# Sliding-window attention block with gated output, residual and final RMS normalisation

A Trainium2 kernel in Tile, and a series of changes to it. Each change is traced through the code, then its result is given.

The kernel handles 4096 rows in 16 blocks of 256: it normalises `x`, projects to queries, keys, values and a gate, attends over a 128-row window with bias and sinks, then applies the output projection, residual and final norm. Operands are split into high and low float16 halves, and large products run either as plain 2×2 block products in the first blocks or as seven-product chains whose weight sums are prepared meanwhile and kept in `wq` or in DRAM tiles `wqs`, `wzs` and `wos`. Python code files the steps after the start-up under a slot and a phase in `work_of`, 25 slots per block with neighbouring blocks overlapping, and `emit` writes the steps out in that order. Tile supplies semaphores and slots from tagged pools; from slot `STATIC` on, the compute engines keep the written order. PSUM is shared as two `tp`, two `s`, one `o` and one each of `pa`, `pb` and `pc`.

## The inputs

The reference program's inputs, by name, type and shape:

~~~text
x: float32 [1, 4096, 1024]
t5_table: float32 [32, 16]
norm_g: float32 [1, 1024]
final_g: float32 [1024]
a_w_in: float32 [1, 1024, 2560]
a_sinks: float32 [1, 16]
a_w_out: float32 [1, 1024, 1024]
b_mu: float32 [0, 6, 1024]
b_w_in: float32 [0, 1024, 4096]
b_w0: float32 [0, 1024]
b_w1: float32 [0, 1024, 64]
b_w2: float32 [0, 64, 1024]
b_a0: float32 [0, 1024]
b_a1: float32 [0, 1024, 64]
b_a2: float32 [0, 64, 1024]
b_k_k: float32 [0, 1024]
b_k_a: float32 [0, 1024]
b_r_k: float32 [0, 16, 64]
b_lnx_w: float32 [0, 1024]
b_lnx_b: float32 [0, 1024]
b_w_out: float32 [0, 1024, 1024]
c_w_in: float32 [0, 1024, 3632]
c_cmp_pos_k: float32 [0, 32, 64]
c_cmp_k_w1: float32 [0, 2048, 128]
c_cmp_k_w2: float32 [0, 128, 64]
c_cmp_pos_v: float32 [0, 32, 64]
c_cmp_v_w1: float32 [0, 2048, 128]
c_cmp_v_w2: float32 [0, 128, 64]
c_w_out: float32 [0, 1024, 1024]
d_w_in: float32 [0, 1024, 2560]
d_conv_w: float32 [0, 4, 1280]
d_conv_b: float32 [0, 1280]
d_gate_a_w: float32 [0, 16, 80, 80]
d_gate_a_b: float32 [0, 1280]
d_gate_x_w: float32 [0, 16, 80, 80]
d_gate_x_b: float32 [0, 1280]
d_lambda: float32 [0, 1280]
d_w_out: float32 [0, 1280, 1024]
~~~

## The kernel

This version passes the check below.

~~~python
import math
from contextlib import ExitStack
import numpy as np
import concourse.bass as bass
import concourse.tile as tile
from concourse import mybir
from concourse._compat import with_exitstack
F32 = mybir.dt.float32
F16 = mybir.dt.float16
I32 = mybir.dt.int32
AF = mybir.ActivationFunctionType
OP = mybir.AluOpType
AX = mybir.AxisListType
T = 4096
D = 1024
H = 16
G = 4
HD = 64
P = 128
KC = D // P
TB = 256
NTB = T // TB
WIN = 128
BUCKETS = 32
MAX_DIST = 128
EPS = 1e-6
BIG = 1e34
SX = 2.0 ** 6
SW = 2.0 ** 6
SQ = 2.0 ** 4
SP = 2.0 ** 10
SY = 2.0 ** 2
SO = 2.0 ** 8
PROJ = SX * SW
SCORE = SQ * SQ * math.sqrt(HD)
YS = SY / (SQ * SP * 2.0 * PROJ)
def one_hot_buckets():
    exact = BUCKETS // 2
    hot = np.zeros((BUCKETS, 2 * WIN), np.float32)
    for y in range(2 * WIN):
        d = (WIN - 1 - y) % WIN
        b = d
        if d >= exact:
            b = exact + int(math.log(d / exact) / math.log(MAX_DIST / exact) * (BUCKETS - exact))
            b = min(b, BUCKETS - 1)
        hot[b, y] = 1.0
    return hot
@with_exitstack
def tile_swa_block(ctx, tc, x, xt, t5, norm_g, final_g, w_q, w_kv, w_z, sinks, w_out, hot, out):
    nc = tc.nc
    NQ, NKV = H * HD, G * HD
    const = ctx.enter_context(tc.tile_pool(name="const", bufs=1))
    work = ctx.enter_context(tc.tile_pool(name="work", bufs=1))
    start = ExitStack()
    ramp = start.enter_context(tc.tile_pool(name="ramp", bufs=1))
    pools = {}
    def open_attn():
        start.close()
        pools["attn"] = ctx.enter_context(tc.tile_pool(name="attn", bufs=1, reuse_waits="tile"))
    def atile(shape, dt, tag, bufs):
        return pools["attn"].tile(shape, dt, tag=tag, name=tag, bufs=bufs)
    psum = ctx.enter_context(tc.tile_pool(name="psum", bufs=1, space=bass.MemoryType.PSUM))
    dram = ctx.enter_context(tc.tile_pool(name="dram", bufs=1, space=bass.MemoryType.DRAM))
    def ps(tag, bufs=1, shape=(P, 512), dt=F32):
        return psum.tile(list(shape), dt, tag=tag, name=tag, bufs=bufs)
    gs = const.tile([P, KC], F32, name="gs")
    mhalf = const.tile([P, 1], F32, name="mhalf")
    nc.vector.memset(mhalf, -0.5)
    warm = const.tile([P, 1], F32, name="warm")
    nc.scalar.activation(warm, mhalf, AF.Square)
    xin, xf = {}, {}
    def load_xin(tb):
        xi = work.tile([P, 2, D], F32, tag="xin", name="xin", bufs=1)
        for t in range(2):
            xin[tb, t] = xi[:, t, :]
            r0 = tb * TB + t * P
            nc.sync.dma_start(xin[tb, t], x[r0:r0 + P, :])
    def load_xf(tb):
        for i in range(2):
            xf[tb, i] = work.tile([P, 4, TB], F32, tag="xf", name="xf", bufs=2)
            nc.sync.dma_start(xf[tb, i], xt[tb, :, 4 * i:4 * i + 4, :])
    def load_kv(kc):
        st = work.tile([P, 512], F32, tag=("q00", "q01", "q10", "q11", "z00", "z01", "z10", "z11")[kc], name="wst",
                       bufs=1)
        nc.sync.dma_start(st, w_kv[kc * P:(kc + 1) * P, :])
        return st
    load_xin(0)
    th = const.tile([BUCKETS, H], F32, name="th")
    nc.sync.dma_start(th, t5)
    hb = work.tile([BUCKETS, 2 * WIN], F32, tag="mc", name="hb", bufs=4)
    nc.sync.dma_start(hb, hot)
    load_xf(0)
    nc.scalar.dma_start(gs, norm_g.rearrange("(c p) -> p c", p=P))
    s1 = const.tile([P, H], F32, name="s1")
    nc.scalar.dma_start(s1, bass.AP(tensor=sinks.tensor, offset=sinks.offset, ap=[[0, P], [1, H]]))
    ORDER = (("11", "X"), ("s1", "Z"), ("s2", "X"), ("12", "W"), ("s3", "X"), ("s4", "Z"), ("22", "X"))
    LEFT = ("11", "s1", "s2", "12", "s3", "s4", "22")
    RIGHT = ("11", "t1", "t2", "21", "t3", "22", "t4")
    PLAIN = {"q": 2, "z": 3, "o": 3}
    BLOCKS = ("11", "12", "21", "22")
    STATIC = 90
    SUMS = {"q": 15, "z": 39, "o": 63}
    FIFTH = 5
    HOME = {"11": 0, "21": 1, "22": 2, "12": 3}
    wq = [const.tile([P, 4, 2, 512], F16, name=f"wq{n}") for n in range(4)]
    wkv = const.tile([P, KC, 2, 512], F16, name="wkv")
    wqs = {n: dram.tile([P, 4, 2, 512], F16, name=f"wqs{n}") for n in (1, 2, 4, 5, 6)}
    wzs = {n: dram.tile([P, 4, 2, 512], F16, name=f"wzs{n}") for n in set(LEFT) | set(BLOCKS)}
    wos = {n: dram.tile([P, 4, 2, 512], F16, name=f"wos{n}") for n in set(RIGHT) | set(BLOCKS)}
    def split(hi, lo, f, scale):
        nc.scalar.activation(hi, f, AF.Copy, scale=scale)
        nc.vector.scalar_tensor_tensor(lo, f, scale, hi, op0=OP.mult, op1=OP.subtract)
    def load_pair(w, c, st):
        for j in range(2):
            nc.sync.dma_start(st[:, j, :], w[(4 * j + c) * P:(4 * j + c + 1) * P, :])
        return st
    def factor(name, left, st):
        def blk(i, j):
            return st[:, j - 1, (i - 1) * 512:i * 512] if left else st[:, i - 1, (j - 1) * 512:j * 512]
        if name[0] not in "st":
            return blk(int(name[0]), int(name[1]))
        dst, l, r, op = {"s1": ((2, 1), (2, 1), (2, 2), OP.add), "s2": ((1, 1), (2, 1), (1, 1), OP.subtract),
                         "s3": ((2, 2), (2, 2), (1, 1), OP.subtract), "s4": ((1, 2), (1, 2), (1, 1), OP.subtract),
                         "t1": ((1, 2), (1, 2), (1, 1), OP.subtract), "t2": ((2, 2), (2, 2), (1, 2), OP.subtract),
                         "t3": ((1, 1), (2, 2), (1, 1), OP.subtract), "t4": ((2, 1), (2, 1), (2, 2), OP.subtract)}[name]
        nc.gpsimd.tensor_tensor(blk(*dst), blk(*l), blk(*r), op=op)
        return blk(*dst)
    def g_of(name, left, c):
        return gs[:, 4 * int(name[1]) - 4 + c:4 * int(name[1]) - 3 + c] if left else SO
    def to_dram(where, c, f, scale):
        w = work.tile([P, 2, 512], F16, tag="op", name="wsp", bufs=4)
        split(w[:, 0], w[:, 1], f, scale)
        nc.scalar.dma_start(where[:, c], w)
    def plain_q(name, c, st):
        w = wq[HOME[name]]
        split(w[:, c, 0], w[:, c, 1], factor(name, True, st), g_of(name, True, c))
    def plain_z(name, raw):
        w = work.tile([P, 4, 2, 512], F16, tag="ws", name="ws", bufs=4)
        for c in range(4):
            split(w[:, c, 0], w[:, c, 1], factor(name, True, raw[c]), g_of(name, True, c))
        WS["z", name] = w
        nc.scalar.dma_start(wzs[name], w)
    def plain_o(c):
        st = load_pair(w_out, c, atile([P, 2, D], F32, "r", 1))
        for name in BLOCKS:
            to_dram(wos[name], c, factor(name, False, st), SO)
    def sums(s, w, c, left, to):
        keep = []
        def load():
            keep.append(load_pair(w, c, work.tile([P, 2, D], F32, tag="stage", name="wst", bufs=1)))
        def scale(j):
            nc.scalar.activation(keep[0][:, j, :], keep[0][:, j, :], AF.Copy, scale=gs[:, 4 * j + c:4 * j + c + 1])
        at("load", s, load)
        if left:
            for j in range(2):
                at("high", s + 3, scale, j)
        for i, (n, name) in enumerate((n, name) for n, name in enumerate(LEFT if left else RIGHT) if name[0] in "st"):
            at("sum", s + 4 + i // 2, lambda name=name: keep.append(factor(name, left, keep[0])))
            at_split(s + 5 + i // 2, lambda n=n, name=name, i=i: to(s + 5 + i // 2, n, name, c, keep[1 + i]))
    def sum_to(s, where, c, f, scale):
        w = work.tile([P, 2, 512], F16, tag="wsp", name="wsp", bufs=3)
        nc.scalar.activation(w[:, 0], f, AF.Copy, scale=scale)
        at("turn", s + 1, lambda: nc.scalar.dma_start(where[:, c], w))
        return lambda: nc.vector.scalar_tensor_tensor(w[:, 1], f, scale, w[:, 0], op0=OP.mult, op1=OP.subtract)
    def sum_q(s, n, name, c, f):
        return sum_to(s, wqs[n], c, f, 1.0)
    def sum_z(s, n, name, c, f):
        return sum_to(s, wzs[name], c, f, 1.0)
    def sum_o(s, n, name, c, f):
        return sum_to(s, wos[name], c, f, SO)
    ji = work.tile([P, 512], I32, tag="mc", name="ji", bufs=4)[:, :P]
    nc.gpsimd.iota(ji, pattern=[[1, P]], base=0, channel_multiplier=-1)
    ident = const.tile([P, P], F32, name="ident")
    nc.vector.tensor_scalar(ident, ji, 0.0, None, op0=OP.is_equal)
    own_m = const.tile([P, P], F16, name="own_m")
    nc.vector.tensor_scalar(own_m, ji, 0.0, None, op0=OP.is_ge)
    ij = work.tile([P, 512], I32, tag="mc", name="ij", bufs=4)[:, :HD]
    for a in range(2):
        nc.gpsimd.iota(ij[a * HD:(a + 1) * HD], pattern=[[-1, HD]], base=0, channel_multiplier=1)
    sel = const.tile([P, HD], I32, name="sel")
    nc.vector.tensor_scalar(sel, ij, 0.0, None, op0=OP.is_ge)
    pre = work.tile([P, 4, P], F32, tag="xt4", name="pre", bufs=1)
    nc.vector.memset(pre[:, 0, HD:], -BIG)
    nc.vector.memset(pre[:, 1, :HD], 0.0)
    for r in range(2):
        nc.vector.tensor_scalar(pre[:, r, r * HD:(r + 1) * HD], ij, 0.0, -BIG, op0=OP.is_lt, op1=OP.mult)
    nc.vector.tensor_scalar(gs, gs, SW, None, op0=OP.mult)
    xs = {}
    sq = {}
    def x_square(tb, t):
        sq[tb, t] = work.tile([P, 1], F32, tag="rs", name="rs", bufs=2)
        nc.scalar.activation(xin[tb, t], xin[tb, t], AF.Square, accum_out=sq[tb, t])
    def power(s, scale, eps, tag):
        ms = work.tile([P, 1], F32, tag=tag + "ms", name="ms", bufs=2)
        nc.vector.tensor_scalar(ms, s, scale, eps, op0=OP.mult, op1=OP.add)
        rr = work.tile([P, 1], F32, tag=tag + "rr", name="rr", bufs=2)
        nc.gpsimd.tensor_tensor(rr, ms, mhalf, op=OP.pow)
        return rr
    def x_factor(tb):
        for t in range(2):
            xs[tb, t] = power(sq.pop((tb, t)), 1.0 / (D * SX * SX), EPS / (SX * SX), "x")
    rows = {}
    def x_row(tb):
        p = ps("tp", 2)[:, 0:TB]
        for t in range(2):
            nc.tensor.transpose(p[:, t * P:(t + 1) * P], xs[tb, t].to_broadcast([P, P]), ident)
        rows[tb] = p
    def x_scale(tb, i):
        f = xf[tb, i]
        nc.vector.tensor_tensor(f, f, rows[tb][:, None, :].to_broadcast([P, 4, TB]), op=OP.mult)
    XB, XS = {}, {}
    def x_split(tb, i):
        d = work.tile([P, 4, 2, TB], F16, tag=f"xb{i}", name="xb", bufs=1)
        nc.scalar.activation(d[:, :, 0, :], xf[tb, i], AF.Copy)
        XB[tb, i] = d
        return lambda: nc.vector.tensor_tensor(d[:, :, 1, :], xf[tb, i], d[:, :, 0, :], op=OP.subtract)
    def x_blk(tb, i, j):
        return xf[tb, i - 1][:, :, (j - 1) * P:j * P]
    SUM = {"t1": ((1, 2), (1, 2), (1, 1)), "t2": ((1, 2), (2, 2), (1, 2)),
           "t3": ((1, 1), (1, 2), (1, 1)), "t4": ((2, 1), (2, 1), (1, 2))}
    def x_sum(tb, n):
        dst, l, r = (x_blk(tb, *b) for b in SUM[n])
        nc.gpsimd.tensor_tensor(dst, l, r, op=OP.subtract)
    def x_sum_split(tb, n):
        s = x_blk(tb, *SUM[n][0])
        d = work.tile([P, 4, 2, P], F16, tag=f"x{n}", name="xs", bufs=1)
        nc.scalar.activation(d[:, :, 0, :], s, AF.Copy)
        XS[tb, n] = d
        return lambda: nc.vector.tensor_tensor(d[:, :, 1, :], s, d[:, :, 0, :], op=OP.subtract)
    PASSES = ((0, 0), (0, 1), (1, 0))
    def right_x(tb, name, kc, xi):
        if name[0] == "t":
            return XS[tb, name][:, kc, xi, :]
        i, t = int(name[0]) - 1, int(name[1]) - 1
        return XB[tb, i][:, kc, xi, t * P:(t + 1) * P]
    WS = {}
    def load_s(key, name, src):
        WS[key, name] = work.tile([P, 4, 2, 512], F16, tag="ws", name="ws", bufs=4)
        nc.sync.dma_start(WS[key, name], src)
    def stream(key, name):
        return lambda kc, wi: WS[key, name][:, kc, wi, :]
    def left_q(name):
        n = LEFT.index(name)
        return (lambda kc, wi: wq[n][:, kc, wi, :]) if n < len(wq) else stream("q", name)
    def load_fifth():
        w = work.tile([P, 4, 2, 512], F16, tag="stage", name="wq4", bufs=1)
        nc.sync.dma_start(w, wqs[4])
        wq.append(w)
    def left_q_plain(name):
        return lambda kc, wi: wq[HOME[name]][:, kc, wi, :]
    def left_z(name):
        return stream("z", name)
    def product_t(tb, left, right, p, place, fresh):
        for c in range(4):
            k = 0
            for kc in range(4):
                for wi, xi in PASSES:
                    nc.tensor.matmul(place(p, c), left(kc, wi)[:, c * P:(c + 1) * P], right_x(tb, right, kc, xi),
                                     start=fresh and c == 0 and k == 0, stop=c == 3 and k == 11,
                                     skip_group_check=not fresh)
                    k += 1
    def place_q(p, c):
        return p.rearrange("p (b s c i) -> p b c s i", b=2, s=2, c=2)[:, c // 2, c % 2]
    def place_z(p, c):
        return p[:, c * P:(c + 1) * P]
    def xx(tb, xi, kc):
        return XB[tb, kc // 4][:, kc % 4, xi, :]
    def proj_k(tb, gp, p):
        k = 0
        for kc in range(KC):
            for wi, xi in PASSES:
                nc.tensor.matmul(p[:, gp * TB:(gp + 1) * TB], wkv[:, kc, wi, gp * P:(gp + 1) * P], xx(tb, xi, kc),
                                 start=k == 0, stop=k == 23)
                k += 1
    Q, V, Z = {}, {}, {}
    K = const.tile([P, 2, 2, 2, P + TB], F16, name="K")
    nc.vector.memset(K[:, :, :, :, TB:], 0.0)
    def copy_m(p, scale):
        m = work.tile([P, 512], F32, tag="mc", name="mc", bufs=4)
        nc.scalar.activation(m, p, AF.Copy, scale=scale)
        return m
    def add_m(p, m):
        c = work.tile([P, 512], F32, tag="cc", name="cc", bufs=2)
        nc.vector.tensor_tensor(c, p, m, op=OP.add)
        return c
    def add_mm(a, b):
        c = work.tile([P, 512], F32, tag="cc", name="cc", bufs=2)
        nc.gpsimd.tensor_tensor(c, a, b, op=OP.add)
        return c
    def done_q(tb, gp, t, f):
        q = work.tile([P, 2, 512], F16, tag=f"q{gp}{t}", name="q", bufs=1)
        half = [slice(e * HD, (e + 1) * HD) for e in range(2)]
        for e in range(2):
            nc.scalar.activation(q[half[e], e], f[half[e]], AF.Copy, scale=SQ / PROJ)
        Q[tb, gp, t] = q
        def low():
            for e in range(2):
                nc.vector.scalar_tensor_tensor(q[half[1 - e], e], f[half[e]], SQ / PROJ, q[half[e], e], op0=OP.mult,
                                               op1=OP.subtract)
        return low
    def shift_k(tb):
        nc.vector.tensor_copy(K[:, :, :, :, 0:P], K[:, :, :, :, TB:])
    def evac_k(tb, p):
        pv = p.rearrange("p (g t) -> p g t", g=2)
        half = [slice(e * HD, (e + 1) * HD) for e in range(2)]
        for e in range(2):
            nc.scalar.activation(K[half[e], e, 0, :, P:], pv[half[e]], AF.Copy, scale=SQ / PROJ)
        for e in range(2):
            nc.vector.scalar_tensor_tensor(K[half[e], e, 1, :, P:], pv[half[e]], SQ / PROJ, K[half[e], e, 0, :, P:],
                                           op0=OP.mult, op1=OP.subtract)
        for e in range(2):
            nc.scalar.activation(K[half[1 - e], e, 0, :, P:], K[half[e], e, 0, :, P:], AF.Copy)
        def low():
            for e in range(2):
                nc.vector.tensor_copy(K[half[1 - e], e, 1, :, P:], K[half[e], e, 1, :, P:])
        return low
    def proj_v(tb, t, p):
        k = 0
        for kc in range(KC):
            for wi, xi in PASSES:
                nc.tensor.matmul(p[:, t * TB:(t + 1) * TB], xx(tb, xi, kc)[:, t * P:(t + 1) * P],
                                 wkv[:, kc, wi, NKV:], start=k == 0, stop=k == 23)
                k += 1
    VF, DV = {}, {}
    DF = {}
    def evac_v(tb, p):
        v = work.tile([P, 2, 2, NKV], F16, tag="v", name="v", bufs=2)
        V[tb] = v
        pv = p.rearrange("p (t f) -> p t f", t=2)
        f = work.tile([P, 2, NKV], F32, tag="vf", name="vf", bufs=2)
        VF[tb] = f
        nc.scalar.activation(f, pv, AF.Copy, scale=SQ / PROJ)
        nc.scalar.activation(v[:, :, 0, :], pv, AF.Copy, scale=SQ / PROJ)
        return lambda: nc.vector.tensor_tensor(v[:, :, 1, :], f, v[:, :, 0, :], op=OP.subtract)
    def diff_v(tb):
        f = VF[tb]
        d = work.tile([P, 2, NKV], F32, tag="mc", name="df", bufs=4)
        if tb:
            nc.gpsimd.tensor_tensor(d[:, 0], f[:, 0], VF[tb - 1][:, 1], op=OP.subtract)
        else:
            nc.gpsimd.tensor_copy(d[:, 0], f[:, 0])
        nc.gpsimd.tensor_tensor(d[:, 1], f[:, 1], f[:, 0], op=OP.subtract)
        DF[tb] = d
    def split_dv(tb):
        d = DF.pop(tb)
        dv = work.tile([P, 2, 2, NKV], F16, tag="dv", name="dv", bufs=1)
        DV[tb] = dv
        nc.scalar.activation(dv[:, :, 0, :], d, AF.Copy)
        return lambda: nc.vector.tensor_tensor(dv[:, :, 1, :], d, dv[:, :, 0, :], op=OP.subtract)
    def done_z(tb, gp, t, f):
        z = work.tile([P, 512], F32, tag=f"z{gp}{t}", name="z", bufs=1)
        nc.scalar.activation(z, f, AF.Tanh, scale=0.5 / PROJ)
        Z[tb, gp, t] = z
        return lambda: nc.vector.scalar_tensor_tensor(z, z, 1.0, f, op0=OP.add, op1=OP.mult)
    bias = const.tile([P, H // 2, HD + P], F32, name="bias")
    sink = const.tile([P, G, 2, 2], F32, name="sink")
    gf = const.tile([P, D], F32, name="gf")
    def make_bias():
        pe = ps("tp", 2)
        nc.tensor.matmul(pe[:H, :2 * WIN], th, hb, start=True, stop=True)
        row = work.tile([H, 2 * WIN], F32, tag="cc", name="row", bufs=2)
        nc.vector.tensor_scalar(row, pe[:H, :2 * WIN], SCORE, None, op0=OP.mult)
        COPIES = 16
        scr = dram.tile([H, COPIES, 2 * WIN], F32, name="scr")
        nc.sync.dma_start(scr, row[:, None, :].to_broadcast([H, COPIES, 2 * WIN]))
        def spread():
            for e in range(2):
                for i in range(0, HD, COPIES):
                    src = bass.AP(tensor=scr.tensor, offset=scr.offset + e * COPIES * 2 * WIN + HD - 1 - i,
                                  ap=[[2 * WIN - 1, COPIES], [2 * COPIES * 2 * WIN, H // 2], [1, HD + P]])
                    nc.sync.dma_start(bias[e * HD + i:e * HD + i + COPIES], src)
        nc.sync.dma_start(gf, bass.AP(tensor=final_g.tensor, offset=final_g.offset, ap=[[0, P], [1, D]]))
        s4 = s1.rearrange("p (g c e) -> p g c e", g=G, c=2)
        for e in range(2):
            for r in range(2):
                nc.vector.tensor_scalar(sink[e * HD:(e + 1) * HD, :, r, :], s4[e * HD:(e + 1) * HD, :, :, e], -1.0,
                                        None, op0=OP.mult)
        return spread
    class Pair:
        def __init__(self, tb, gp, t):
            self.tb, self.gp, self.t = tb, gp, t
            self.first = tb == 0 and t == 0
            self.s, self.pt, self.pm, self.c = {}, {}, {}, None
        def scores(self, e):
            for r in range(2):
                self.half(e, r)
        def half(self, e, r):
            q = Q[self.tb, self.gp, self.t]
            s = ps("s", 2, (P, 2, 256))
            for hp in range(2):
                lhs = q[:, e, (2 * hp + r) * P:(2 * hp + r + 1) * P]
                for hl in range(2):
                    k = K[:, e, hl, self.gp]
                    if r == 0:
                        rhs = k[:, self.t * P:self.t * P + 3 * HD]
                    else:
                        a = k[:, self.t * P + 3 * HD:self.t * P + 4 * HD]
                        rhs = bass.AP(tensor=a.tensor, offset=a.offset, ap=[a.ap[0], [-HD, 3], [1, HD]])
                    nc.tensor.matmul(s[:, hp, 0:3 * HD], lhs, rhs, start=hl == 0, stop=hl == 1)
            self.s[e, r] = s
        def post(self, e):
            g = 2 * self.gp + e
            if not self.c:
                self.c = atile([P, 8, P + 1], F32, "c", 2)
                self.m = work.tile([P, 8], F32, tag="m", name="m", bufs=3)
                self.l = work.tile([P, 8], F32, tag="l", name="l", bufs=3)
                sk = sink[:, 2 * self.gp:2 * self.gp + 2].rearrange("p g r c -> p (g r c)")
                nc.gpsimd.tensor_copy(self.c[:, :, P], sk)
            for r in range(2):
                s = self.s.pop((e, r))
                dst, src = s[:, :, 0:HD], s[:, :, 2 * HD:3 * HD]
                if r:
                    dst, src = src, dst
                nc.vector.copy_predicated(dst, sel[:, None, :].to_broadcast([P, 2, HD]), src)
                for hp in range(2):
                    u = 4 * e + 2 * r + hp
                    b = bias[:, 2 * g + hp, (1 - r) * HD:(1 - r) * HD + P]
                    sv = s[:, hp, r * HD:r * HD + P]
                    cu = self.c[:, u, :P]
                    if self.first:
                        nc.vector.tensor_tensor(cu, sv, b, op=OP.add)
                        sv, b = cu, pre[:, r, :]
                    nc.vector.tensor_tensor_reduce(out=cu, in0=sv, in1=b, scale=-1.0 / SCORE,
                                                   scalar=sink[:, g, r, hp:hp + 1], op0=OP.add, op1=OP.min,
                                                   accum_out=self.m[:, u:u + 1])
        def exps(self, e):
            for u in range(4 * e, 4 * e + 4):
                cu = self.c[:, u, :]
                nc.scalar.activation(cu, cu, AF.Exp, bias=self.m[:, u:u + 1], scale=-1.0,
                                     accum_out=self.l[:, u:u + 1])
        def normalise(self, e):
            rl = work.tile([P, 4], F32, tag="rl", name="rl", bufs=3)
            nc.vector.reciprocal(rl, self.l[:, 4 * e:4 * e + 4])
            cu = [self.c[:, 4 * e + u, :P] for u in range(4)]
            for u in (0, 2):
                nc.vector.tensor_scalar(cu[u], cu[u], rl[:, u:u + 1], None, op0=OP.mult)
            def odd():
                for u in (1, 3):
                    nc.scalar.activation(cu[u], cu[u], AF.Copy, scale=rl[:, u:u + 1])
            return odd
        def turn(self, e):
            p = ps("tp", 2)
            pv = p.rearrange("p (h q) -> p h q", h=4)
            for u in range(4):
                r, hp = divmod(u, 2)
                nc.tensor.transpose(pv[:, 2 * hp:2 * hp + 2, r * HD:(r + 1) * HD], self.c[:, 4 * e + u, :P], ident)
            w = atile([P, 2, 512], F16, f"pt{e}", 1)
            m = atile([P, 2, 512], F16, f"pm{e}", 1)
            self.pt[e], self.pm[e] = w, m
            nc.scalar.activation(w[:, 0], p, AF.Copy, scale=SP)
            def low():
                nc.vector.scalar_tensor_tensor(w[:, 1], p, SP, w[:, 0], op0=OP.mult, op1=OP.subtract)
                nc.vector.tensor_tensor(m.rearrange("p l (h q) -> p (l h) q", h=4),
                                        w.rearrange("p l (h q) -> p (l h) q", h=4),
                                        own_m[:, None, :].to_broadcast([P, 8, P]), op=OP.mult)
            return low
        def values(self):
            o = ps("o")
            tb, t = self.tb, self.t
            if self.first:
                todo = [(self.pm, V[tb], 0)]
            else:
                todo = [(self.pt, V[tb] if t else V[tb - 1], 1 - t), (self.pm, DV[tb], t)]
            n = 3 * len(todo)
            k = 0
            for w, v, vt in todo:
                for vi, pi in PASSES:
                    for e in range(2):
                        g = 2 * self.gp + e
                        nc.tensor.matmul(o[e * HD:(e + 1) * HD, :], v[:, vt, vi, g * HD:(g + 1) * HD], w[e][:, pi],
                                         start=k == 0, stop=k == n - 1)
                    k += 1
            self.o = o
        def gate(self):
            y = atile([P, 512], F32, f"y{self.gp}{self.t}", 1)
            nc.vector.scalar_tensor_tensor(y, self.o, YS, Z[self.tb, self.gp, self.t], op0=OP.mult, op1=OP.mult)
            Y[self.tb, self.t, self.gp] = y
    Y = {}
    R = {}
    def load_r(tb):
        r = atile([P, 2, D], F32, "r", 1)
        for t in range(2):
            R[tb, t] = r[:, t, :]
            r0 = tb * TB + t * P
            nc.sync.dma_start(R[tb, t], x[r0:r0 + P, :])
    YO = {}
    YSUM = {"s1": ((1, 0), (1, 0), (1, 1), OP.add), "s2": ((1, 0), (1, 0), (0, 0), OP.subtract),
            "s4": ((0, 1), (0, 1), (1, 0), OP.subtract), "s3": ((1, 0), (1, 1), (1, 0), OP.subtract)}
    def sum_y(tb, name):
        dst, l, r, op = YSUM[name]
        nc.gpsimd.tensor_tensor(Y[(tb, *dst)], Y[(tb, *l)], Y[(tb, *r)], op=op)
    def split_y(tb, name):
        s = Y[(tb, *YSUM[name][0])] if name in YSUM else Y[tb, int(name[0]) - 1, int(name[1]) - 1]
        YO[name] = work.tile([P, 2, 512], F16, tag="op", name="yo", bufs=4)
        yo = YO[name]
        nc.scalar.activation(yo[:, 0], s, AF.Copy)
        return lambda: nc.vector.tensor_tensor(yo[:, 1], s, yo[:, 0], op=OP.subtract)
    def product_o(left, right, p, fresh):
        k = 0
        for c in range(4):
            for wi, yi in PASSES:
                nc.tensor.matmul(p, YO[left][:, yi, c * P:(c + 1) * P], right(c, wi), start=fresh and k == 0,
                                 stop=k == 11, skip_group_check=not fresh)
                k += 1
    def res(tb, t, eh):
        return R[tb, t][:, eh * 512:(eh + 1) * 512]
    CS = 1.0 / (SY * SO)
    def add_p(tb, t, eh, p):
        r = res(tb, t, eh)
        nc.vector.scalar_tensor_tensor(r, p, CS, r, op0=OP.mult, op1=OP.add)
    def add_c(tb, t, eh, m):
        r = res(tb, t, eh)
        nc.gpsimd.tensor_tensor(r, r, m, op=OP.add)
    def out_square(tb, t):
        junk = work.tile([P, D], F16, tag="op", name="junk", bufs=4)
        sq["o", tb, t] = work.tile([P, 1], F32, tag="ss", name="ss", bufs=2)
        nc.scalar.activation(junk, R[tb, t], AF.Square, accum_out=sq["o", tb, t])
    def out_factor(tb, t):
        R[tb, t, "rr"] = power(sq.pop(("o", tb, t)), 1.0 / D, EPS, "o")
    def out_store(tb, t):
        r = R[tb, t]
        nc.vector.scalar_tensor_tensor(r, r, R[tb, t, "rr"], gf, op0=OP.mult, op1=OP.mult)
        r0 = tb * TB + t * P
        nc.sync.dma_start(out[r0:r0 + P, :], r)
    SLOTS = 25
    total = SLOTS * (NTB + 1) + 30
    PHASES = ("bank", "attn", "sum", "norm", "turn", "high", "move", "low", "soft", "load", "main", "scores")
    work_of = [{n: [] for n in PHASES} for _ in range(total)]
    def at(phase, s, f, *a):
        work_of[s][phase].append(lambda: f(*a))
    def at_two(first, second, s, f, *a):
        rest = []
        at(first, s, lambda: rest.append(f(*a)))
        at(second, s, lambda: rest[0]())
    def at_split(s, f, *a):
        at_two("high", "low", s, f, *a)
    banks = {}
    def bank(key, name):
        banks[key] = ps(f"p{name}")
        return banks[key]
    def filler(slots, key, name, f, evac):
        at("main", slots[0], lambda: f(0, bank(key, name)))
        at("main", slots[1], lambda: f(1, banks[key]))
        at_two("bank", "low", slots[1] + 1, lambda: evac(banks[key]))
    def chain(slots, key, names, f, steps, last_low):
        def go(n):
            b = "XZW".index(ORDER[n][1])
            p = bank((key, b), names[b]) if n in (0, 1, 3) else banks[key, b]
            f(n, p)
        for n, s in enumerate(slots):
            at("main", s, go, n)
            def empty(n=n):
                return steps[n](banks[key, "XZW".index(ORDER[n][1])])
            if n == 6 and last_low:
                at_two("bank", "low", s + 1, empty)
            else:
                at("bank", s + 1, empty)
    def chain_t(S, tb, key, names, left, place, done):
        keep = {}
        k = key
        def copy(name):
            return lambda p: keep.update({name: copy_m(p, 1.0)})
        def add(name, m):
            return lambda p: keep.update({name: add_m(p, keep[m])})
        steps = [copy("m1"), copy("m5"), copy("u2"), add("11", "m1"), copy("u3"), add("12", "u2"),
                 lambda p: done(tb, 1, 0, p)]
        chain(S[k], (key, tb), names,
              lambda n, p: product_t(tb, left(LEFT[n]), RIGHT[n], p, place, n in (0, 1, 3)), steps, True)
        at("sum", S[k + "p22"], lambda: keep.update({"22": add_mm(keep["u3"], keep["m5"])}))
        for gp, t in ((0, 0), (0, 1), (1, 1)):
            at_split(S[f"{k}s{gp + 1}{t + 1}"], lambda gp=gp, t=t: done(tb, gp, t, keep[f"{gp + 1}{t + 1}"]))
    def plain(slots, key, names, f, done):
        for b, (i, j) in enumerate(((1, 1), (1, 2), (2, 1), (2, 2))):
            def go(k, b=b, i=i, j=j):
                if k == 1:
                    bank((key, b), names[b])
                f(i, j, k, banks[key, b], k == 1)
            for k in (1, 2):
                at("main", slots[2 * b + k - 1], go, k)
            def empty(b=b, i=i, j=j):
                return done(i - 1, j - 1, banks[key, b]) or (lambda: None)
            at_two("bank", "low", slots[2 * b + 1] + 1, empty)
    def plain_t(slots, tb, key, names, left, place, done):
        plain(slots, (key, tb), names,
              lambda i, j, k, p, fresh: product_t(tb, left(f"{i}{k}"), f"{k}{j}", p, place, fresh),
              lambda gp, t, p: done(tb, gp, t, p))
    STEADY = {
        "q": (0, 1, 3, 5, 6, 4, 9), "k": (7, 8), "v": (10, 12), "z": (11, 13, 14, 15, 17, 16, 20),
        "o": (43, 44, 46, 48, 49, 47, 52),
        "qplain": (0, 1, 2, 3, 4, 5, 6, 6), "zplain": (11, 13, 14, 15, 16, 17, 20, 20),
        "oplain": (43, 44, 46, 47, 48, 49, 50, 50),
        "qp22": 9, "qs11": 7, "qs12": 6, "qs22": 15, "vd": 14, "dv": 18,
        "zp22": 20, "zs11": 18, "zs12": 29, "zs22": 26,
        "op": (50, 48, 49, 55), "on": (52, 56), "om": (54, 58), "os": (58, 61), "res": 40,
        "ysum": {"s1": 41, "s2": 43, "s4": 44, "s3": 46},
        "ysplit": {"11": 40, "s1": 42, "12": 41, "s2": 44, "s4": 45, "s3": 47, "22": 49},
        "yplain": {"11": 40, "12": 41, "21": 44, "22": 45},
        "pairs": {(0, 0): (10, 11, 14, 20, 22, 12, 13, 17, 18, 20, 25, 27),
                  (1, 0): (16, 17, 21, 22, 27, 18, 21, 23, 24, 26, 29, 31),
                  (0, 1): (22, 23, 25, 26, 33, 24, 25, 28, 29, 32, 36, 38),
                  (1, 1): (26, 28, 30, 35, 37, 29, 30, 33, 35, 37, 39, 40)},
        "xload": 5, "xq": (11, 11), "xm": 12, "xr": 13, "xscale": (14, 14), "xsplit": (16, 19),
        "xsum": {"t1": 17, "t2": 22, "t3": 26, "t4": 27},
        "xsumsplit": {"t1": 19, "t2": 24, "t3": 29, "t4": 28},
    }
    SHORT = (0, 1, 2, 3, 5, 2, 3, 4, 5, 7, 8, 9)
    def moved(pairs, by):
        return {p: tuple(s + d for s in v) for (p, v), d in zip(pairs.items(), by)}
    FIRST = dict(STEADY, k=(0, 1), v=(2, 3), qplain=(4, 5, 6, 7, 8, 9, 10, 10), vd=5, dv=6,
                 zplain=(11, 12, 13, 14, 15, 16, 17, 17), xload=8, pairs=moved(STEADY["pairs"], (3, 2, 2, 1)))
    LAST = dict(STEADY, vd=13, dv=15, zs12=18, zp22=19, zs22=20,
                pairs={p: tuple(s + d for d in SHORT) for p, s in zip(STEADY["pairs"], (11, 14, 17, 20))},
                o=(31, 32, 33, 35, 36, 34, 37), op=(34, 35, 35, 37), on=(37, 38), om=(38, 39), os=(38, 39), res=32,
                ysum={"s1": 30, "s2": 31, "s4": 32, "s3": 33},
                ysplit={"11": 29, "s1": 30, "12": 31, "s2": 31, "s4": 32, "s3": 34, "22": 34})
    PLAIN_X = dict(xsplit=(21, 22), xsum={"t1": 22, "t2": 24, "t3": 26, "t4": 27},
                   xsumsplit={"t1": 23, "t2": 25, "t3": 29, "t4": 28})
    NEXT_TO_LAST = dict(STEADY, op=(49, 48, 47, 51), on=(50, 54), om=(51, 55), os=(52, 56))
    def block(tb):
        s0 = SLOTS * tb
        plan = {0: FIRST, NTB - 2: NEXT_TO_LAST, NTB - 1: LAST}.get(tb, STEADY)
        def there(v):
            if isinstance(v, dict):
                return {k: there(a) for k, a in v.items()}
            return tuple(s0 + s for s in v) if isinstance(v, tuple) else s0 + v
        isplain = {n: tb < m for n, m in PLAIN.items()}
        if isplain["z"]:
            plan = dict(plan, **PLAIN_X)
        S = {k: there(v) for k, v in plan.items()}
        if isplain["q"]:
            plain_t(S["qplain"], tb, "q", "cabc" if tb == 0 else "abca", left_q_plain, place_q, done_q)
        else:
            for n in range(4 if tb < FIFTH else 5, 7):
                at("load", S["q"][n] - 4, load_s, "q", LEFT[n], wqs[n])
            chain_t(S, tb, "q", "abc", left_q, place_q, done_q)
        at("attn", S["k"][1], shift_k, tb)
        filler(S["k"], ("k", tb), "a" if tb == 0 else "b", lambda a, p: proj_k(tb, a, p),
               lambda p: evac_k(tb, p))
        filler(S["v"], ("v", tb), "b" if tb == 0 else "c", lambda a, p: proj_v(tb, a, p), lambda p: evac_v(tb, p))
        at("sum", S["vd"], diff_v, tb)
        at_split(S["dv"], split_dv, tb)
        if isplain["z"]:
            slots = S["zplain"]
            for b, s in zip(BLOCKS, (slots[0] - 4, slots[0] - 3, slots[4] - 4, slots[5] - 4)):
                if tb:
                    at("load", s, load_s, "z", b, wzs[b])
            plain_t(slots, tb, "z", "abca" if tb == 0 else "baba", left_z, place_z, done_z)
        else:
            for n, s in enumerate(S["z"]):
                at("load", s - 4, load_s, "z", LEFT[n], wzs[LEFT[n]])
            chain_t(S, tb, "z", "bac", left_z, place_z, done_z)
        for (gp, t), (sc0, po0, ex0, no0, tu0, sc1, po1, ex1, no1, tu1, va, ga) in S["pairs"].items():
            pr = Pair(tb, gp, t)
            for e, (sc, po, ex, no, tu) in enumerate(((sc0, po0, ex0, no0, tu0), (sc1, po1, ex1, no1, tu1))):
                at("scores", sc, pr.scores, e)
                at("attn", po, pr.post, e)
                at("soft", ex, pr.exps, e)
                at_two("norm", "soft", no, pr.normalise, e)
                at_two("turn", "low", tu, pr.turn, e)
            at("attn", va, pr.values)
            at("attn", ga, pr.gate)
        if isplain["o"]:
            slots = S["oplain"]
            for n, (b, s) in enumerate(zip(("11", "21", "12", "22") * 2, slots)):
                at("load", s - 4, load_s, ("o", n), b, wos[b])
            for b, s in S["yplain"].items():
                at_split(s, split_y, tb, b)
            plain(slots, ("o", tb), "cbac" if tb + 1 < PLAIN["z"] else "cabc",
                  lambda i, j, k, p, fresh: product_o(f"{i}{k}", stream(("o", 4 * i + 2 * j + k - 7), f"{k}{j}"), p,
                                                      fresh),
                  lambda t, eh, p: add_p(tb, t, eh, p))
        else:
            for n, s in enumerate(S["o"]):
                at("load", s - 4, load_s, "o", RIGHT[n], wos[RIGHT[n]])
            for n, s in S["ysum"].items():
                at("sum", s, sum_y, tb, n)
            for n, s in S["ysplit"].items():
                at_split(s, split_y, tb, n)
            keep = {}
            def copy(name):
                return lambda p: keep.update({name: copy_m(p, CS)})
            steps = [copy(0), copy(1), copy(2), lambda p: add_p(tb, 0, 0, p), copy(3), lambda p: add_p(tb, 0, 1, p),
                     lambda p: add_p(tb, 1, 0, p)]
            chain(S["o"], ("o", tb), "cab", lambda n, p: product_o(LEFT[n], stream("o", RIGHT[n]), p, n in (0, 1, 3)),
                  steps, False)
            for i, (t, eh) in enumerate(((0, 0), (1, 1), (0, 1), (1, 1))):
                at("sum", S["op"][i], lambda i=i, t=t, eh=eh: add_c(tb, t, eh, keep[i]))
        at("load", S["res"], load_r, tb)
        for t in range(2):
            at("soft", S["on"][t], out_square, tb, t)
            at("attn", S["om"][t], out_factor, tb, t)
            at("move", S["os"][t], out_store, tb, t)
        if tb + 1 < NTB:
            at("load", S["xload"], load_xin, tb + 1)
            at("load", S["xload"], load_xf, tb + 1)
            for t in range(2):
                at("soft", S["xq"][t], x_square, tb + 1, t)
            at("attn", S["xm"], x_factor, tb + 1)
            at("attn", S["xr"], x_row, tb + 1)
            for i in range(2):
                at("move", S["xscale"][i], x_scale, tb + 1, i)
                at_split(S["xsplit"][i], x_split, tb + 1, i)
            if tb + 1 >= min(PLAIN["q"], PLAIN["z"]):
                for n in SUM:
                    at("sum", S["xsum"][n], x_sum, tb + 1, n)
                    at_split(S["xsumsplit"][n], x_sum_split, tb + 1, n)
    for tb in range(NTB):
        block(tb)
    spread_bias = make_bias()
    for t in range(2):
        x_square(0, t)
    x_factor(0)
    x_row(0)
    for i in range(2):
        x_scale(0, i)
    kv = [load_kv(kc) for kc in range(KC)]
    raw = {}
    for c in range(4):
        st = (work.tile([P, 2, D], F32, tag="ws", name="wst", bufs=4) if c < 3 else
              ramp.tile([P, 2, D], F32, tag="raw3", name="wst", bufs=1))
        raw["q", c] = load_pair(w_q, c, st)
    spread_bias()
    for c in range(3):
        raw["z", c] = load_pair(w_z, c, ramp.tile([P, 2, D], F32, tag=f"raw{c}", name="wst", bufs=1))
    for i in range(2):
        for kc in range(4 * i, 4 * i + 4):
            split(wkv[:, kc, 0], wkv[:, kc, 1], kv[kc], gs[:, kc:kc + 1])
        x_split(0, i)()
    for name in BLOCKS:
        for c in range(4):
            plain_q(name, c, raw["q", c])
    raw["z", 3] = load_pair(w_z, 3, ramp.tile([P, 2, D], F32, tag="raw3", name="wst", bufs=1))
    for n, name in enumerate(BLOCKS):
        at("move", (6, 7, 9, 11)[n], lambda name=name: plain_z(name, [raw["z", c] for c in range(4)]))
    work_of[12]["bank"].insert(0, open_attn)
    at("load", 12, lambda: nc.sync.dma_start(wqs[6], wq[HOME["22"]]))
    for c in range(4):
        at("move", (18, 22, 25, 28)[c], plain_o, c)
        sums(SUMS["q"] + 6 * c, w_q, c, True, sum_q)
        sums(SUMS["z"] + 6 * c, w_z, c, True, sum_z)
        sums(SUMS["o"] + 6 * c, w_out, c, False, sum_o)
    for n in (1, 2):
        at("load", SLOTS * PLAIN["q"] - 6 + n, lambda n=n: nc.sync.dma_start(wq[n], wqs[n]))
    at("load", SLOTS * FIFTH - 10, load_fifth)
    def emit(slots):
        for s in slots:
            for n in PHASES:
                for f in work_of[s][n]:
                    f()
    emit(range(STATIC))
    with tc.manual_schedule(engines={mybir.EngineType.PE, mybir.EngineType.Activation, mybir.EngineType.DVE,
                                     mybir.EngineType.Pool}):
        emit(range(STATIC, total))
def kernel(**inputs):
    import concourse.bacc as bacc
    from concourse.bass_utils import run_bass_kernel_spmd
    nc = bacc.Bacc("TRN2", target_bir_lowering=False, num_devices=1, dynamic_dma_scratch_size=1024)
    arrays, args = {}, []
    def give(name, a):
        a = np.ascontiguousarray(a)
        arrays[name] = a
        args.append(nc.dram_tensor(name, a.shape, mybir.dt.from_np(a.dtype), kind="ExternalInput").ap())
    def rows(a):
        return np.asarray(a, np.float32)
    x = rows(inputs["x"]).reshape(T, D)
    w = rows(inputs["a_w_in"]).reshape(D, -1)
    nq, nkv = H * HD, G * HD
    def heads(a):
        return a.reshape(D, 2, 2, H // G, HD).transpose(0, 1, 3, 2, 4).reshape(D, nq)
    give("in_x", x)
    give("in_xt", x.reshape(NTB, TB, KC, P).transpose(0, 3, 2, 1))
    for n in ("t5_table", "norm_g", "final_g"):
        give(f"in_{n}", rows(inputs[n]).reshape(-1) if n != "t5_table" else rows(inputs[n]))
    give("in_wq", heads(w[:, :nq]))
    give("in_wkv", w[:, nq:nq + 2 * nkv])
    give("in_wz", heads(w[:, nq + 2 * nkv:]))
    give("in_a_sinks", rows(inputs["a_sinks"]).reshape(H))
    give("in_wo", rows(inputs["a_w_out"]).reshape(2, 2, H // G, HD, D).transpose(0, 2, 1, 3, 4).reshape(nq, D))
    give("in_hot", one_hot_buckets())
    args.append(nc.dram_tensor("out_0", (T, D), F32, kind="ExternalOutput").ap())
    with tile.TileContext(nc, schedule_with_timeline_sim=True) as tc:
        tile_swa_block(tc, *args)
    r = run_bass_kernel_spmd(nc, [arrays], core_ids=[0])
    return np.asarray(r.results[0]["out_0"]).reshape(1, T, D)
~~~

## The check

Each version is built for the chip and then run in the instruction-level simulator with its race detector on. The run must end, and the outputs must be finite and agree with the reference within bounds. A version can fail by a data race (a PSUM bank conflict among them), a semaphore race, a deadlock, NaN or inf, wrong values, a read of memory that it has not written, or a refusal by the build. The simulator fills memory that was never written with NaN and refuses most reads of bytes that still belong to an earlier tile. Tile gives a tile its slot at its first write; tiles of one tag take their slots in the order in which the code first writes them, while other ready work may be reordered; a deadlock over slots is found when the kernel is built.

## Change 1, to the kernel above

~~~diff
--- before.py
+++ after.py
@@ -79,11 +79,13 @@
         for i in range(2):
             xf[tb, i] = work.tile([P, 4, TB], F32, tag="xf", name="xf", bufs=2)
             nc.sync.dma_start(xf[tb, i], xt[tb, :, 4 * i:4 * i + 4, :])
+    EARLY = 8
     def load_kv(kc):
         st = work.tile([P, 512], F32, tag=("q00", "q01", "q10", "q11", "z00", "z01", "z10", "z11")[kc], name="wst",
                        bufs=1)
         nc.sync.dma_start(st, w_kv[kc * P:(kc + 1) * P, :])
         return st
+    kv = [load_kv(kc) for kc in range(EARLY)]
     load_xin(0)
     th = const.tile([BUCKETS, H], F32, name="th")
     nc.sync.dma_start(th, t5)
~~~

The change adds an `EARLY` constant and loads all eight `w_kv` chunks into `kv` ahead of `load_xin(0)`, keeping the later line that loads them and rebinds `kv`. Two things are to be checked: whether each early tile of tags `q00` to `z11` gives up its single slot to the later tile of its tag, and whether the splits into `wkv` read tiles whose own DMA has landed.

Tags `q00` to `z11` have `bufs=1`, and `load_kv` makes one tile of 128 × 512 float32 in each, 2048 bytes per partition. An early tile has a single accessor, its own `nc.sync.dma_start(st, w_kv[kc * P:(kc + 1) * P, :])`, which waits for nothing. The later tile of the tag is first written by a second such DMA. The Trainium skill's page "DMA: Bandwidth & Descriptors" states that one queue does not order two DMAs, but here the slot changes hands only on release, and release waits for the early DMA's completion. That wait points backward in the code, so every tag gives up its slot without a circle.

The line `kv = [load_kv(kc) for kc in range(KC)]` replaces the list with eight new tiles, `KC` being 1024 / 128 = 8. It stands before the loop that calls `split(wkv[:, kc, 0], wkv[:, kc, 1], kv[kc], gs[:, kc:kc + 1])`. Each split therefore reads a later tile, fully covered by its own DMA, and Tile makes both reads wait for it. The early copies are read by nobody, so `wkv` receives the same values.

Verdict: it passes the check.

Result: the version passed the check.

## Change 2, to the kernel above

~~~diff
--- before.py
+++ after.py
@@ -158,12 +158,16 @@
             at("sum", s + 4 + i // 2, lambda name=name: keep.append(factor(name, left, keep[0])))
             at_split(s + 5 + i // 2, lambda n=n, name=name, i=i: to(s + 5 + i // 2, n, name, c, keep[1 + i]))
     def sum_to(s, where, c, f, scale):
-        w = work.tile([P, 2, 512], F16, tag="wsp", name="wsp", bufs=3)
+        w = work.tile([P, 2, 512], F16, tag="wsp", name="wsp", bufs=2)
         nc.scalar.activation(w[:, 0], f, AF.Copy, scale=scale)
         at("turn", s + 1, lambda: nc.scalar.dma_start(where[:, c], w))
         return lambda: nc.vector.scalar_tensor_tensor(w[:, 1], f, scale, w[:, 0], op0=OP.mult, op1=OP.subtract)
     def sum_q(s, n, name, c, f):
-        return sum_to(s, wqs[n], c, f, 1.0)
+        if n >= 4:
+            return sum_to(s, wqs[n], c, f, 1.0)
+        w = wq[n]
+        nc.scalar.activation(w[:, c, 0], f, AF.Copy)
+        return lambda: nc.vector.tensor_tensor(w[:, c, 1], f, w[:, c, 0], op=OP.subtract)
     def sum_z(s, n, name, c, f):
         return sum_to(s, wzs[name], c, f, 1.0)
     def sum_o(s, n, name, c, f):
~~~

The change cuts tag `wsp` to two buffers and makes `sum_q` split the `s1` and `s2` sums straight into `wq[1]` and `wq[2]` instead of storing them to `wqs`. Two things are to be checked: whether `wq[1]` and `wq[2]` keep their plain blocks until the last `left_q_plain` product reads them, and whether `wqs[1]` and `wqs[2]` are written before any DMA reads them.

`SUMS["q"]` is 15, and `sums` splits `s1` and `s2` at slot 15 + 6c + 5, that is 20, 26, 32 and 38. Block 1 is still plain: its `qplain` slots are 25 to 31, and `left_q_plain` reads `wq[1]` and `wq[2]` through `HOME` at 29, 30 and 31. Chunks 0 and 1 of both tiles have been replaced by sums at 20 and 26. That is a fault, but the numbers stay finite and would show only when the outputs are compared.

`wqs[n]` for n of 1 and 2 was filled by `nc.scalar.dma_start(where[:, c], w)` inside `sum_to`. `sum_q` now reaches `sum_to` only when `n >= 4`, so nothing writes these two DRAM tiles. The line `at("load", SLOTS * PLAIN["q"] - 6 + n, ...)` remains, and at slot 45 it issues `nc.sync.dma_start(wq[n], wqs[n])` for n = 1. All 128 × 4 × 2 × 512 = 524288 elements of that source were never written and hold NaN. This read comes before any output comparison, and it also overwrites the sums held in `wq[1]`.

Verdict: it produces NaN or inf.

Result: the version produced NaN or inf.

~~~text
NonfiniteError: wqs1_93 has 524288 nan elements, 100%
~~~

## Change 3, on top of change 1

~~~diff
--- before.py
+++ after.py
@@ -98,9 +98,9 @@
     ORDER = (("11", "X"), ("s1", "Z"), ("s2", "X"), ("12", "W"), ("s3", "X"), ("s4", "Z"), ("22", "X"))
     LEFT = ("11", "s1", "s2", "12", "s3", "s4", "22")
     RIGHT = ("11", "t1", "t2", "21", "t3", "22", "t4")
-    PLAIN = {"q": 2, "z": 3, "o": 3}
+    PLAIN = {"q": 2, "z": 3, "o": 2}
     BLOCKS = ("11", "12", "21", "22")
-    STATIC = 90
+    STATIC = 40
     SUMS = {"q": 15, "z": 39, "o": 63}
     FIFTH = 5
     HOME = {"11": 0, "21": 1, "22": 2, "12": 3}
@@ -160,12 +160,16 @@
             at("sum", s + 4 + i // 2, lambda name=name: keep.append(factor(name, left, keep[0])))
             at_split(s + 5 + i // 2, lambda n=n, name=name, i=i: to(s + 5 + i // 2, n, name, c, keep[1 + i]))
     def sum_to(s, where, c, f, scale):
-        w = work.tile([P, 2, 512], F16, tag="wsp", name="wsp", bufs=3)
+        w = work.tile([P, 2, 512], F16, tag="wsp", name="wsp", bufs=2)
         nc.scalar.activation(w[:, 0], f, AF.Copy, scale=scale)
         at("turn", s + 1, lambda: nc.scalar.dma_start(where[:, c], w))
         return lambda: nc.vector.scalar_tensor_tensor(w[:, 1], f, scale, w[:, 0], op0=OP.mult, op1=OP.subtract)
     def sum_q(s, n, name, c, f):
-        return sum_to(s, wqs[n], c, f, 1.0)
+        if n >= 4:
+            return sum_to(s, wqs[n], c, f, 1.0)
+        w = wq[n]
+        nc.scalar.activation(w[:, c, 0], f, AF.Copy)
+        return lambda: nc.vector.tensor_tensor(w[:, c, 1], f, w[:, c, 0], op=OP.subtract)
     def sum_z(s, n, name, c, f):
         return sum_to(s, wzs[name], c, f, 1.0)
     def sum_o(s, n, name, c, f):
@@ -345,7 +349,7 @@
         DF[tb] = d
     def split_dv(tb):
         d = DF.pop(tb)
-        dv = work.tile([P, 2, 2, NKV], F16, tag="dv", name="dv", bufs=1)
+        dv = work.tile([P, 2, 2, NKV], F16, tag="dv", name="dv", bufs=2)
         DV[tb] = dv
         nc.scalar.activation(dv[:, :, 0, :], d, AF.Copy)
         return lambda: nc.vector.tensor_tensor(dv[:, :, 1, :], d, dv[:, :, 0, :], op=OP.subtract)
@@ -715,7 +719,7 @@
     x_row(0)
     for i in range(2):
         x_scale(0, i)
-    kv = [load_kv(kc) for kc in range(KC)]
+    kv += [load_kv(kc) for kc in range(EARLY, KC)]
     raw = {}
     for c in range(4):
         st = (work.tile([P, 2, D], F32, tag="ws", name="wst", bufs=4) if c < 3 else
@@ -741,8 +745,6 @@
         sums(SUMS["q"] + 6 * c, w_q, c, True, sum_q)
         sums(SUMS["z"] + 6 * c, w_z, c, True, sum_z)
         sums(SUMS["o"] + 6 * c, w_out, c, False, sum_o)
-    for n in (1, 2):
-        at("load", SLOTS * PLAIN["q"] - 6 + n, lambda n=n: nc.sync.dma_start(wq[n], wqs[n]))
     at("load", SLOTS * FIFTH - 10, load_fifth)
     def emit(slots):
         for s in slots:
~~~

The change makes `sum_q` write `wq[1]` and `wq[2]` directly, drops their reload, lowers `PLAIN["o"]` and `STATIC`, resizes `wsp` and `dv`, and extends `kv` instead of reloading it. Two things are to be checked: whether the order fixed from slot 40 gives every tile, `wsp` included, its slot without deadlock, and whether `wq[1]` and `wq[2]` hold their plain blocks for every `left_q_plain` read.

From slot 40 the `wsp` tiles come from the `z` splits, starting at 44, and the `o` splits, starting at 68. Two tiles are written in phase `high` of one slot, and their DMAs go out in `turn` of the next, which `PHASES` puts ahead of that slot's `high`. Two buffers thus never face a third writer before both senders have been emitted, and each wait looks back to earlier code. `dv` only gains a buffer, and `kv +=` over `range(EARLY, KC)`, which is `range(8, 8)`, adds nothing. No circle arises there.

`sum_q` overwrites chunk c of `wq[1]` and `wq[2]` at slot 15 + 6c + 5: 20, 26, 32, 38. Block 0 finishes its plain query products at slot 10, but `PLAIN["q"]` is 2 and block 1 runs `qplain` at 25 to 31. Its left blocks `21` and `22`, `wq[1]` and `wq[2]` by `HOME`, are read at 29, 30 and 31. Tile makes those reads wait for the earlier writes, so chunks 0 and 1 hold `s1` and `s2`. Half the contraction for `gp` = 1 uses foreign weights: block 1's rows, 256 to 511, come out finite and wrong.

Verdict: it gives wrong values.

Result: the version gave wrong values.

~~~text
output 0 (1, 4096, 1024): relative error 2.102e-01 (under 2e-2 is asked for); farthest at (0, 493, 668): -2.7216379642486572 for 1.6179730892181396
~~~

## Change 4, to the kernel above

~~~diff
--- before.py
+++ after.py
@@ -478,7 +478,8 @@
     Y = {}
     R = {}
     def load_r(tb):
-        r = atile([P, 2, D], F32, "r", 1)
+        r = (atile([P, 2, D], F32, "r", 1) if tb < NTB - 1 else
+             work.tile([P, 2, D], F32, tag="xin", name="xin", bufs=1))
         for t in range(2):
             R[tb, t] = r[:, t, :]
             r0 = tb * TB + t * P
@@ -522,6 +523,30 @@
         nc.vector.scalar_tensor_tensor(r, r, R[tb, t, "rr"], gf, op0=OP.mult, op1=OP.mult)
         r0 = tb * TB + t * P
         nc.sync.dma_start(out[r0:r0 + P, :], r)
+    def end_half(tb, t, eh):
+        r = res(tb, t, eh)
+        junk = work.tile([P, 512], F16, tag="op", name="junk", bufs=4)
+        s = work.tile([P, 1], F32, tag="rs", name="es", bufs=2)
+        nc.scalar.activation(junk, r, AF.Square, accum_out=s)
+        if eh == 0:
+            ms = work.tile([P, 1], F32, tag="oms", name="ms", bufs=2)
+            nc.vector.tensor_scalar(ms, s, 1.0 / D, EPS, op0=OP.mult, op1=OP.add)
+            R["ms", t] = ms
+        else:
+            ms = work.tile([P, 1], F32, tag="xms", name="ms", bufs=2)
+            nc.vector.scalar_tensor_tensor(ms, s, 1.0 / D, R["ms", t], op0=OP.mult, op1=OP.add)
+            rr = work.tile([P, 1], F32, tag="orr", name="rr", bufs=2)
+            nc.gpsimd.tensor_tensor(rr, ms, mhalf, op=OP.pow)
+            R["rr", t] = rr
+        nc.vector.tensor_tensor(r, r, gf[:, eh * 512:(eh + 1) * 512], op=OP.mult)
+    def end_store(tb, t):
+        rr = R["rr", t]
+        r0 = tb * TB + t * P
+        a, b = res(tb, t, 0), res(tb, t, 1)
+        nc.vector.tensor_scalar(a, a, rr, None, op0=OP.mult)
+        nc.scalar.activation(b, b, AF.Copy, scale=rr)
+        nc.sync.dma_start(out[r0:r0 + P, 0:512], a)
+        nc.sync.dma_start(out[r0:r0 + P, 512:], b)
     SLOTS = 25
     total = SLOTS * (NTB + 1) + 30
     PHASES = ("bank", "attn", "sum", "norm", "turn", "high", "move", "low", "soft", "load", "main", "scores")
@@ -610,9 +635,7 @@
                  zplain=(11, 12, 13, 14, 15, 16, 17, 17), xload=8, pairs=moved(STEADY["pairs"], (3, 2, 2, 1)))
     LAST = dict(STEADY, vd=13, dv=15, zs12=18, zp22=19, zs22=20,
                 pairs={p: tuple(s + d for d in SHORT) for p, s in zip(STEADY["pairs"], (11, 14, 17, 20))},
-                o=(31, 32, 33, 35, 36, 34, 37), op=(34, 35, 35, 37), on=(37, 38), om=(38, 39), os=(38, 39), res=32,
-                ysum={"s1": 30, "s2": 31, "s4": 32, "s3": 33},
-                ysplit={"11": 29, "s1": 30, "12": 31, "s2": 31, "s4": 32, "s3": 34, "22": 34})
+                oplain=(24, 27, 26, 28, 29, 32, 30, 33), yplain={"11": 21, "12": 24, "21": 27, "22": 30}, res=25)
     PLAIN_X = dict(xsplit=(21, 22), xsum={"t1": 22, "t2": 24, "t3": 26, "t4": 27},
                    xsumsplit={"t1": 23, "t2": 25, "t3": 29, "t4": 28})
     NEXT_TO_LAST = dict(STEADY, op=(49, 48, 47, 51), on=(50, 54), om=(51, 55), os=(52, 56))
@@ -624,6 +647,8 @@
                 return {k: there(a) for k, a in v.items()}
             return tuple(s0 + s for s in v) if isinstance(v, tuple) else s0 + v
         isplain = {n: tb < m for n, m in PLAIN.items()}
+        last = tb == NTB - 1
+        isplain["o"] |= last
         if isplain["z"]:
             plan = dict(plan, **PLAIN_X)
         S = {k: there(v) for k, v in plan.items()}
@@ -661,14 +686,14 @@
             at("attn", ga, pr.gate)
         if isplain["o"]:
             slots = S["oplain"]
-            for n, (b, s) in enumerate(zip(("11", "21", "12", "22") * 2, slots)):
+            for s, n, b in sorted((s, n, ("11", "21", "12", "22")[n % 4]) for n, s in enumerate(slots)):
                 at("load", s - 4, load_s, ("o", n), b, wos[b])
             for b, s in S["yplain"].items():
                 at_split(s, split_y, tb, b)
-            plain(slots, ("o", tb), "cbac" if tb + 1 < PLAIN["z"] else "cabc",
+            plain(slots, ("o", tb), "bacb" if last else "cbac" if tb + 1 < PLAIN["z"] else "cabc",
                   lambda i, j, k, p, fresh: product_o(f"{i}{k}", stream(("o", 4 * i + 2 * j + k - 7), f"{k}{j}"), p,
                                                       fresh),
-                  lambda t, eh, p: add_p(tb, t, eh, p))
+                  lambda t, eh, p: (add_p(tb, t, eh, p), end_half(tb, t, eh) if last else None)[1])
         else:
             for n, s in enumerate(S["o"]):
                 at("load", s - 4, load_s, "o", RIGHT[n], wos[RIGHT[n]])
@@ -687,6 +712,9 @@
                 at("sum", S["op"][i], lambda i=i, t=t, eh=eh: add_c(tb, t, eh, keep[i]))
         at("load", S["res"], load_r, tb)
         for t in range(2):
+            if last:
+                at("soft", S["oplain"][4 * t + 3] + 1, end_store, tb, t)
+                continue
             at("soft", S["on"][t], out_square, tb, t)
             at("attn", S["om"][t], out_factor, tb, t)
             at("move", S["os"][t], out_store, tb, t)
~~~

The change gives the last block the plain output product on a new timetable, puts its residual in tag `xin`, and normalises it by halves through `end_half` and `end_store`. Two things are to be checked: whether the four `op` buffers suffice while both final blocks' `YO` and `junk` tiles interleave, and whether each PSUM bank named by `"bacb"` is evacuated before its next product starts.

Slots here count from 375, where the last block starts. Block 14 writes `YO` tiles `11, 12, s1, s2, s4, s3, 22` at 15, 16, 17, 19, 20, 22, 24, last read at 18, 23, 19, 21, 22, 24, 27; its `junk` comes at 25 and 29. The last block writes `11, 12, 21, 22` at 21, 24, 27, 30, last read at 26, 28, 30, 33, with `junk` at 28, 29, 33, 34. Slots 21, 22, 24 and 25 are fullest: at 24, block 14's `s3` and `22` and the last block's `11` and `12` make exactly four. Every name is rebound after its old reader, so four buffers suffice.

`"bacb"` starts products in `pb`, `pa`, `pc`, `pb` at 24, 26, 29, 30 and empties them through `add_p` at 28, 29, 33, 34. Block 14 empties `pb`, `pa`, `pc` at 24, 23 and 28 in phase `bank`, which precedes `main`; the second `pb` start at 30 follows the evacuation at 28. The residual's `xin` slot was last used by `x_square` at absolute slot 361, well before its load at absolute slot 400. The last block's gates write the `y` tiles at 20, 23, 26 and 29, after block 14's last reads of them at 18, 20, 22 and 24. Weight loads stand four slots before their products and in the same order, so the `ws` slots pass on in reading order. Each bank is free in time.

Verdict: it passes the check.

Result: the version passed the check.
